# A change to a kernel

A Trainium2 kernel in raw Bass. Each change is traced through the code before it is run; then its result is given, and at the end why.

## The inputs

From the reference program:

~~~python
D_MODEL = 1024
BATCH = 1
SEQ = 512
DEPTH = 1
DEC_BATCH = 8
DEC_SEQ = 1
PAST_LEN = 1024
PAGE_SIZE = 128
LRU_WIDTH = D_MODEL // 2
LRU_BLOCKS = 8
LRU_BLOCK = LRU_WIDTH // LRU_BLOCKS
CONV_WIDTH = 4
LRU_C = 8.0
N_HEADS = 8
N_KV_HEADS = 2
HEAD_DIM = 64
Q_PER_KV = N_HEADS // N_KV_HEADS
ATTN_WIDTH = N_HEADS * HEAD_DIM
KV_WIDTH = N_KV_HEADS * HEAD_DIM
WINDOW = 128
BLOCK = 128
MIX_WIDTH = LRU_WIDTH + ATTN_WIDTH
IN_WIDTH = 2 * LRU_WIDTH + ATTN_WIDTH + 2 * KV_WIDTH
SPLITS = (LRU_WIDTH, 2 * LRU_WIDTH, 2 * LRU_WIDTH + ATTN_WIDTH, 2 * LRU_WIDTH + ATTN_WIDTH + KV_WIDTH)
N_GROUPS = 4
EXPERTS_PER_GROUP = 8
N_EXPERTS = N_GROUPS * EXPERTS_PER_GROUP
TOP_K = 2
D_EXPERT = D_MODEL // 4
DEEPNORM_ALPHA = (2.0 * DEPTH) ** 0.25
DEEPNORM_BETA = (8.0 * DEPTH) ** -0.25
LN_EPS = 1e-5
RMS_EPS = 1e-6
kernel_name = 'hymba_rglru_swa_sink_hier_moe_deepnorm_step'
~~~

The reference program's inputs, by name, type and shape:

~~~text
x_prompt: float32 [1, 512, 1024]
x_sample: float32 [8, 1, 1024]
c_prompt: float32 [1, 1024]
c_sample: float32 [8, 1024]
state_conv: float32 [1, 8, 3, 512]
state_h: float32 [1, 8, 512]
cache_k: float32 [1, 8, 128, 2, 64]
cache_v: float32 [1, 8, 128, 2, 64]
w_ada: float32 [1, 1024, 6144]
b_ada: float32 [1, 6144]
w_in: float32 [1, 1024, 1792]
conv_w: float32 [1, 4, 512]
conv_b: float32 [1, 512]
w_rg_a: float32 [1, 8, 64, 64]
b_rg_a: float32 [1, 8, 64]
w_rg_x: float32 [1, 8, 64, 64]
b_rg_x: float32 [1, 8, 64]
lru_lambda: float32 [1, 512]
sinks: float32 [1, 8]
g_lru: float32 [1, 512]
g_attn: float32 [1, 512]
w_out: float32 [1, 1024, 1024]
ln1_g: float32 [1, 1024]
ln1_b: float32 [1, 1024]
w_group: float32 [1, 1024, 4]
b_group: float32 [1, 4]
w_router: float32 [1, 4, 1024, 8]
b_router: float32 [1, 4, 8]
w_gate: float32 [1, 32, 1024, 256]
w_up: float32 [1, 32, 1024, 256]
w_down: float32 [1, 32, 256, 1024]
ln2_g: float32 [1, 1024]
ln2_b: float32 [1, 1024]
~~~

## The kernel

This version passes the check below. Parts that the changes do not touch are left out, as marked.

~~~python
import concourse.bass as bass
from concourse import mybir
from contextlib import ExitStack
F32 = mybir.dt.float32
BF16 = mybir.dt.bfloat16
I32 = mybir.dt.int32
U32 = mybir.dt.uint32
ALU = mybir.AluOpType
ACT = mybir.ActivationFunctionType
AX = mybir.AxisListType
P = 128
D = 1024
KD = D // P
T = 512
NS = 8
NT = T + NS
TT = T // P
HALF = 256
NC = NS + 1
W = 512
FW = W // P
INW = 1792
CW = 4
LB = 64
NH, NKV, HD = 8, 2, 64
G = NH // NKV
WIN = 128
NG, EPG, NE = 4, 8, 32
DE = 256
CAP = 64
NPAIR = NE // 2
MAXSTEP = (2 * NT + (CAP - 1) * NPAIR) // CAP
RING = 4
AHEAD = RING - 1
TURNS = (MAXSTEP + RING - 1) // RING
MINTURNS = NPAIR // RING
NSTEP = RING * TURNS + RING
ALPHA = 2.0 ** 0.25
LN_EPS = 1e-5
RMS_EPS = 1e-6
SCALE = HD ** -0.5
NEG = -1e30
NOWHERE = 1 << 20
CONV = T + CW - 1 + NS * CW
XC = CONV - (CW - 1)
S0 = T + CW - 1
XH = XC // 2
def build(nc, A, O):
    ctx = ExitStack()
    with ctx:
# ... lines 51 to 57 left out
        def place(name, shape, off, dt=F32):
            return nc.alloc_sbuf_tensor_at(name, shape, dt, offset=off)
        def row(name, shape, region, off, dt=F32):
            return place(name, shape, at[region] + off, dt)
        def small(name, shape, dt=F32):
            n = 1
            for s in shape[1:]:
                n *= s
            n *= 2 if dt == BF16 else 4
            t = place(name, shape, small_at[0], dt)
            small_at[0] += (n + 31) // 32 * 32
            assert small_at[0] <= nc.sbuf_usable_end, small_at
            return t
        late_at = [27648]
        def late(name, shape, dt=F32):
            n = 4
            for d in shape[1:]:
                n *= d
            t = row(name, shape, "w", late_at[0], dt)
            late_at[0] += (n + 31) // 32 * 32
            assert late_at[0] <= size["w"]
            return t
# ... lines 80 to 93 left out
        X = row("X", [P, RING, D], "w", 0)
        XT = row("XT", [P, 2, KD, P], "w", 16384)
        silu_g = row("silu_g", [P, DE], "w", 24576)
        z = row("z", [P, DE], "w", 25600)
        zT = row("zT", [P, 2, P], "w", 26624)
        yo = row("yo", [P, RING, D], "y", 0)
# ... lines 100 to 129 left out
        PT = row("PT", [P, 2, NKV, G * P], "r", 80064)
# ... lines 131 to 136 left out
        LGT = row("LGT", [NG + NE, NT], "r", 90112)
        rs = row("rs", [P, 264], "r", 96448)
        gb = row("gb", [P, D], "r", 67584)
        EXW = 2 * KD * DE + 2 * D
        GU = 2 * KD * DE
        SETS = 3
        wex = [row("wex0", [P, 2, EXW], "r", 0), row("wex1", [P, 2, EXW], "r", 8 * EXW), row("wex2", [P, 2, EXW], "x", 0)]
        yy = row("yy", [P, TT + 1, 2, D], "r", 0)
        ff = row("ff", [P, 2, D], "r", 81920)
# ... lines 146 to 189 left out
        LG = row("LG", [P, TT + 1, NG + NE], "y", 11776)
        le = row("le", [P, TT + 1, NE], "y", 12512)
        cand = row("cand", [P, TT + 1, NE], "y", 13152)
        eq = row("eq", [P, TT + 1, NE], "y", 13792)
        gt = row("gt", [P, 4, TT + 1, NG], "y", 14432)
        col = late("col", [P, 8, TT + 1])
        rk = late("rk", [P, (TT + 1) * 2, NE])
        spair = late("spair", [P, NSTEP])
        rank_i = late("rank_i", [P, 2, TT + 1, 2], I32)
        third = late("third", [P, NSTEP], I32)
        place_i = late("place_i", [P, NSTEP], I32)
        wneed = late("wneed", [P, 2, NSTEP], I32)
        turns = late("turns", [P, 2], I32)
        idx_all = late("idx_all", [P, NSTEP, 2], I32)
        gidx = late("gidx", [P, RING], I32)
        sidx = late("sidx", [P, RING], I32)
        mark = small("mark", [P, 1])
        B = [ctx.enter_context(nc.psum_tensor(f"B{i}", [P, 512], F32)) for i in range(8)]
        m_dram = nc.dram_tensor("m_dram", (NC, 6, D), F32).ap()
        h_dram = nc.dram_tensor("h_dram", (NT, D), F32).ap()
        x1_dram = nc.dram_tensor("x1_dram", (NT, D), F32).ap()
        y_dram = nc.dram_tensor("y_dram", (2 * NT, D), F32).ap()
        table = nc.dram_tensor("table", (2 * NSTEP * CAP, 2), I32).ap()
        def sem(name):
            return ctx.enter_context(nc.semaphore(name))
        c_in, x_in, small_in, kv_in, brow_in, wrg_in = (sem(n) for n in ("c_in", "x_in", "small_in", "kv_in", "brow_in", "wrg_in"))
        ada_in = [sem(f"ada_in{i}") for i in range(4)]
        ada2_in = [sem(f"ada2_in{i}") for i in range(4)]
        win_in = [sem(f"win_in{i}") for i in range(3)]
        wout_in, mod_in, smod_in, lnp_in, wr_in = (sem(n) for n in ("wout_in", "mod_in", "smod_in", "lnp_in", "wr_in"))
        w_in = [sem(f"w_in{i}") for i in range(SETS)]
        down_in = ada_in[:SETS]
        consts, kz_zero = sem("consts"), sem("kz_zero")
        csil_ready, cT_ps, cT_ready = sem("csil_ready"), sem("cT_ps"), sem("cT_ready")
        xT_ps, xT_v, xT_a, xs_ps = sem("xT_ps"), sem("xT_v"), sem("xT_a"), sem("xs_ps")
        small_ps, small_ready = sem("small_ps"), sem("small_ready")
        ada_used, m_ready, m_stored = sem("ada_used"), sem("m_ready"), sem("m_stored")
        mT_ps, mT_ready = sem("mT_ps"), sem("mT_ready")
        h_v, h_a = sem("h_v"), sem("h_a")
        win_ps, zin_ready = sem("win_ps"), sem("zin_ready")
        xc_ready, gate_ps, gate_tanh, decay_ready = sem("xc_ready"), sem("gate_ps"), sem("gate_tanh"), sem("decay_ready")
        bnorm_ready, broot_ready, lru_done, gelu_ready = sem("bnorm_ready"), sem("broot_ready"), sem("lru_done"), sem("gelu_ready")
        sp_exp, ylru = sem("sp_exp"), sem("ylru")
        kv_ready, q_ready = sem("kv_ready"), sem("q_ready")
        vt_ps, vt_ready = sem("vt_ps"), sem("vt_ready")
        kcT_ps, kcT_ready, qz_ready, ss_ps = sem("kcT_ps"), sem("kcT_ready"), sem("qz_ready"), sem("ss_ps")
        snb_ready, sexp_done, sP_ready, sPT_ps, sPT_ready, sO_ps, sO_stored = (sem(n) for n in (
            "snb_ready", "sexp_done", "sP_ready", "sPT_ps", "sPT_ready", "sO_ps", "sO_stored"))
        S_ps, S_masked, nb_ready, exp_done, rden_ready, P_ready, Pv_ready = (sem(n) for n in (
            "S_ps", "S_masked", "nb_ready", "exp_done", "rden_ready", "P_ready", "Pv_ready"))
        PT_ps, PT_ready, O_ps, O_stored = (sem(n) for n in ("PT_ps", "PT_ready", "O_ps", "O_stored"))
        sq_ready, ss_sum_ps, ms_ready, rs_ready, rT_ready = (sem(n) for n in (
            "sq_ready", "ss_sum_ps", "ms_ready", "rs_ready", "rT_ready"))
        yg_ready, L_ps, A_ps, L_ready, A_used = (sem(n) for n in (
            "yg_ready", "L_ps", "A_ps", "L_ready", "A_used"))
        var_ready, std_ready, norm_ready, xhat_ready, x1_ready, h2_ready = (sem(n) for n in (
            "var_ready", "std_ready", "norm_ready", "xhat_ready", "x1_ready", "h2_ready"))
        h2_stored, x1_stored = [sem("h2_stored0"), sem("h2_stored1")], sem("x1_stored")
        h2T_ps, h2T_v, h2T_a, lgT_ps, lgT_ready, lg_ps = (sem(n) for n in (
            "h2T_ps", "h2T_v", "h2T_a", "lgT_ps", "lgT_ready", "lg_ps"))
        top_ready, top_exp, hot_ready, rank_ps, rows_ready, slot_ready = (sem(n) for n in (
            "top_ready", "top_exp", "hot_ready", "rank_ps", "rows_ready", "slot_ready"))
        tab_init, tab_done, count_ps, steps_ready = (sem(n) for n in (
            "tab_init", "tab_done", "count_ps", "steps_ready"))
        idx_in, idx_ready = sem("idx_in"), sem("idx_ready")
        X_in = [sem(f"X_in{j}") for j in range(RING)]
        XT_ps, XT_v, XT_a, gu_ps, silu_done, z_ready, zT_ps, zT_ready, y_ps, y_v, y_a = (sem(n) for n in (
            "XT_ps", "XT_v", "XT_a", "gu_ps", "silu_done", "z_ready", "zT_ps", "zT_ready", "y_ps", "y_v", "y_a"))
        y_out = [sem(f"y_out{j}") for j in range(RING)]
        experts_done, yy_in, out_ready, out_done = sem("experts_done"), [sem(f"yy_in{i}") for i in range(TT + 1)], sem("out_ready"), [sem("out_done0"), sem("out_done1")]
        y0_ready, ysum_ready, gated, scaled = (sem(n) for n in ("y0_ready", "ysum_ready", "gated", "scaled"))
        state_done, cache_done = sem("state_done"), sem("cache_done")
        dve_step, act_step, pool_step = sem("dve_step"), sem("act_step"), sem("pool_step")
        ORDER = [0, 8, 1, 9, 2, 10, 3, 11, 12, 13, 4, 5, 6, 7]
        WCH = [0, 4, 1, 5, 6, 2, 3]
        GELU_AT, K_AT = 10, 8
        LAST = [max(q for q in range(len(ORDER)) if ORDER[q] // 2 == c) for c in WCH]
        HALVES = [(0, HALF), (HALF, NT - HALF)]
        TILES = [(t, P) for t in range(TT)] + [(TT, NS)]
        block = ctx.enter_context(nc.Block())
        def pair_rows(ap):
            return ap.rearrange("(p k) n -> p k n", k=KD)
        wg_d = A["w_gate"][0].rearrange("e (p k) f -> e p k f", k=KD)
        wu_d = A["w_up"][0].rearrange("e (p k) f -> e p k f", k=KD)
        wd_d = A["w_down"][0].rearrange("e (p k) d -> e p k d", k=2)
        @block.sync
        def _(sp):
            sp.dma_start(crow[0:NS, :], A["c_sample"][:, :]).then_inc(c_in, 16)
            sp.dma_start(crow[NS:NC, :], A["c_prompt"][:, :]).then_inc(c_in, 16)
            sp.dma_start(x_tok[:, 0:TT, :], A["x_prompt"][0].rearrange("(t p) d -> p t d", p=P)).then_inc(x_in, 16)
            sp.dma_start(x_tok[0:NS, TT, :], A["x_sample"].rearrange("b s d -> (b s) d")).then_inc(x_in, 16)
            wa = A["w_ada"][0].rearrange("(p k) n -> p k n", k=KD)
            for j in range(KD):
                if j >= 4:
                    sp.wait_ge(ada_used, j - 3)
                sp.dma_start(ada[:, j % 4, :], wa[:, j, 0:2048]).then_inc(ada_in[j % 4], 16)
            wi = pair_rows(A["w_in"][0])
            for n, c in enumerate(WCH):
                if n >= 3:
                    sp.wait_ge(win_ps, 2 * (LAST[n - 3] + 1))
                sp.dma_start(win[:, n % 3, :, :], wi[:, :, c * 256:(c + 1) * 256]).then_inc(win_in[n % 3], 16)
                if n == 3:
                    sp.dma_start(kc[:, :, :], A["cache_k"][0].rearrange("b w k d -> w b (k d)")).then_inc(kv_in, 16)
                    sp.dma_start(vc[:, :, :], A["cache_v"][0].rearrange("b w k d -> w b (k d)")).then_inc(kv_in, 16)
                    sp.dma_start(brt[0:NG, :], A["b_group"].rearrange("a g -> g a")).then_inc(kv_in, 16)
                    sp.dma_start(brt[NG:NG + NE, :], A["b_router"][0].rearrange("g (e a) -> (g e) a", a=1)).then_inc(kv_in, 16)
                    for o, a in ((8, "cache_k"), (9, "cache_v")):
                        sp.dma_start(O[o][0, :, 0:WIN - 1].rearrange("b w k d -> b w (k d)"),
                                      A[a][0, :, 1:WIN].rearrange("b w k d -> b w (k d)")).then_inc(cache_done, 16)
                    sp.dma_start(O[6][0, :, 0:CW - 2, :], A["state_conv"][0, :, 1:CW - 1, :]).then_inc(cache_done, 16)
            def load_expert(e, p, q, parts=(True, True)):
                got = w_in[p % SETS]
                to = wex[p % SETS]
                if isinstance(e, int):
                    g, u_, d = (w[e].rearrange("p k f -> p (k f)") for w in (wg_d, wu_d, wd_d))
                else:
                    g, u_, d = (w[bass.ds(e, 1)].rearrange("a p k f -> p (a k f)") for w in (wg_d, wu_d, wd_d))
                if parts[0]:
                    sp.dma_start(to[:, q, 0:KD * DE], g).then_inc(got, 16)
                    sp.dma_start(to[:, q, KD * DE:GU], u_).then_inc(got, 16)
                if parts[1]:
                    sp.dma_start(to[:, q, GU:EXW], d).then_inc(down_in[p % SETS], 16)
            md = m_dram.rearrange("i a n -> i (a n)")
            def store_modulation(r, rows_):
                sp.wait_ge(m_ready, 2 * r)
                for g in range(4):
                    c0 = r * 2048 + g * 512
                    sp.dma_start(md[:, c0:c0 + 512], rows_[32 * g:32 * g + NC, :]).then_inc(m_stored, 16)
            store_modulation(1, m_sb[:, 1, :])
            sp.wait_ge(ylru, FW)
            sp.wait_ge(m_stored, 16 * 4)
# ... lines 321 to 362 left out
            def load_pair(i, j):
                last_step = sp.value_load(pend_i[0:1, bass.ds(SETS * i + (j - SETS), 1)], min_val=1, max_val=MAXSTEP)
                for half, done in enumerate((gu_ps, y_ps)):
                    sp.wait_ge(done, last_step)
                    for q in range(2):
                        load_expert(2 * SETS * i + (2 * j + q), j, q, (half == 0, half == 1))
# ... lines 369 to 373 left out
            last_step = sp.value_load(pend_i[0:1, NPAIR - 2:NPAIR - 1], min_val=1, max_val=MAXSTEP)
            sp.wait_ge(y_ps, last_step)
            sp.dma_start(mod[:, 0, :], m_dram[NS:NC, 5, :].broadcast_to((P, D))).then_inc(lnp_in, 16)
            sp.dma_start(smod[:, 3, :], m_dram[0:NS, 5, :]).then_inc(lnp_in, 16)
# ... lines 378 to 391 left out
        def _(pool):
            steps = [0]
            def link(ins):
                steps[0] += 1
                ins.then_inc(pool_step, 1)
                pool.wait_ge(pool_step, steps[0])
            def step(ins):
                steps[0] += 1
                ins.then_inc(pool_step, 1)
# ... lines 401 to 500 left out
            def counted(*values):
                values = [v if isinstance(v, int) else pool.to_reg(v) for v in values]
                pool.wait_ge(tab_init, 16)
                return values if len(values) > 1 else values[0]
            def gather(j, s, n):
                pool.tensor_copy(gidx[:, j:j + 1], idx_all[:, bass.ds(s, 1), 0]).then_inc(idx_ready, 1)
                pool.wait_ge(idx_ready, counted(n + 1))
                pool.indirect_dma_start(X[:, j, :], None, h_dram[:, :],
                                        bass.IndirectOffsetOnAxis(ap=gidx[:, j:j + 1], axis=0),
                                        bounds_check=NT - 1, oob_is_err=False).then_inc(X_in[j], 16)
            def scatter(j, s):
                outputs = counted(s + 1)
                pool.wait_ge(y_v, outputs)
                pool.wait_ge(y_a, outputs)
                pool.tensor_copy(sidx[:, j:j + 1], idx_all[:, bass.ds(s, 1), 1]).then_inc(idx_ready, 1)
                pool.wait_ge(idx_ready, counted(AHEAD + 2 * s + 2))
                pool.indirect_dma_start(y_dram[:, :], bass.IndirectOffsetOnAxis(ap=sidx[:, j:j + 1], axis=0),
                                        yo[:, j, :], None, bounds_check=2 * NT - 1,
                                        oob_is_err=False).then_inc(y_out[j], 16)
            def turn(i, peeled):
                for j in range(RING):
                    s = RING * i + j
                    if not (peeled and j == 0):
                        pool.wait_ge(XT_ps, counted(2 * s))
                    gather((j + AHEAD) % RING, s + AHEAD, AHEAD + 2 * s)
                    scatter(j, s)
# ... lines 527 to 542 left out
            def gate2(t, n):
                f = yy[0:n, t, 0, :]
                pool.wait_ge(ysum_ready, t + 1)
                pool.tensor_tensor(f, f, mod[:, 0, :] if t < TT else smod[0:NS, 3, :], ALU.mult).then_inc(gated, 1)
            def bias2(t, n):
                pool.wait_ge(scaled, t + 1)
                if t >= 2:
                    pool.wait_ge(out_done[t % 2], 16 * (t // 2))
                pool.tensor_tensor(yout[0:n, t % 2, :], yy[0:n, t, 0, :], mod[0:n, 4, :], ALU.add).then_inc(out_ready, 1)
# ... lines 552 to 557 left out
        def _(act):
            steps = [0]
            def link(ins):
                steps[0] += 1
                ins.then_inc(act_step, 1)
                act.wait_ge(act_step, steps[0])
            act.wait_ge(c_in, 32)
            act.activation(csil[:, :], crow[:, :], ACT.Silu).then_inc(csil_ready, 1)
            act.dma_start(prm[0:16, :], A["conv_w"][0].rearrange("k (f p) -> (k f) p", p=P)).then_inc(small_in, 16)
            for n, a in enumerate(("conv_b", "b_rg_a", "b_rg_x", "lru_lambda", "g_lru", "g_attn")):
# ... lines 568 to 601 left out
            def copy_cached_keys():
                for n in range(2):
                    act.wait_ge(kcT_ps, n + 1)
                    act.activation(kbT[:, 4 * n:4 * n + 4, 0:WIN], B[6 + n][:, :].rearrange("p (b w) -> p b w", w=WIN),
                                   ACT.Copy).then_inc(kcT_ready, 1)
            def sample_exponentials():
                act.wait_ge(snb_ready, 1)
                for n in range(2):
                    act.activation(sv[:, 3, n:n + 1], sink_s[:, 0:1], ACT.Exp, bias=sv[:, 2, n:n + 1]).then_inc(sexp_done, 1)
                for n in range(2):
                    act.activation(ps[:, n, :], ps[:, n, :], ACT.Exp, scale=SCALE, bias=sv[:, 2, n:n + 1],
                                   accum_out=sv[:, 4, n:n + 1]).then_inc(sexp_done, 1)
# ... lines 614 to 653 left out
            for f in range(FW):
                act.activation(sq[:, f, :], yT[:, f, :], ACT.Square).then_inc(sq_ready, 1)
            def exps(b):
                keys = slice(0, 2 * P) if b else slice(P, 2 * P)
                act.wait_ge(nb_ready, 2 * (b + 1))
                act.activation(es[:, b % 2, :], es[:, b % 2, :], ACT.Exp).then_inc(exp_done, 1)
                for h in range(NH):
                    act.activation(Pm[b % 3][:, h, keys], Pm[b % 3][:, h, keys], ACT.Exp, scale=SCALE,
                                   bias=nb[:, b % 2, h:h + 1], accum_out=sums[:, b % 2, h:h + 1]).then_inc(exp_done, 1)
            def pt_count(b):
                return 0 if b == 0 else 2 + 4 * (b - 1)
            def evacuate_PT(b):
                first = pt_count(b)
                kbs = (0, 1) if b else (1,)
                for n, (kb, kv) in enumerate((kb, kv) for kv in range(NKV) for kb in kbs):
                    act.wait_ge(PT_ps, first + n + 1)
                    if b and n == 0:
                        act.wait_ge(O_ps, b)
                    act.activation(PT[:, kb, kv, :], B[4 + n % 2][:, :], ACT.Copy).then_inc(PT_ready, 1)
            for b in range(TT + 1):
                if b < TT:
                    exps(b)
                if b >= 1:
                    evacuate_PT(b - 1)
            act.wait_ge(sO_stored, 2)
            act.wait_ge(O_stored, 2 * TT)
            for f in range(FW, 2 * FW):
                act.activation(sq[:, f, :], yT[:, f, :], ACT.Square).then_inc(sq_ready, 1)
            act.wait_ge(ms_ready, 1)
            act.activation(rs[:, :], rs[:, :], ACT.Sqrt).then_inc(rs_ready, 1)
            def mixer_out(t, n):
                act.wait_ge(L_ps, t + 1)
                if t >= 2:
                    act.wait_ge(x1_ready, t - 1)
                for c in range(2):
                    src = B[c][:, :] if t < TT else B[0][32 * c:32 * c + n, :]
                    act.activation(u[0:n, t % 2, c * 512:(c + 1) * 512], src, ACT.Copy, scale=rT[0:n, t, 0:1]).then_inc(L_ready, 1)
            def xhat(t, n):
                act.wait_ge(var_ready, t + 1)
                act.activation(st1[0:n, 1:2], st1[0:n, 0:1], ACT.Sqrt).then_inc(std_ready, 1)
                act.wait_ge(norm_ready, t + 1)
                act.activation(u[0:n, t % 2, :], u[0:n, t % 2, :], ACT.Identity, scale=st1[0:n, 2:3],
                               bias=st1[0:n, 3:4]).then_inc(xhat_ready, 1)
            def copy_h2T(t, n):
                act.wait_ge(h2T_ps, 2 * t + 2)
                act.activation(h2T[:, 4:8, t * P:t * P + n], B[5][:, :].rearrange("p (k m) -> p k m", m=P)[:, :, 0:n], ACT.Copy).then_inc(h2T_a, 1)
            act.wait_ge(rT_ready, 3)
            for i in range(TT + 2):
                if i <= TT:
                    mixer_out(*TILES[i])
                    xhat(*TILES[i])
                if i >= 1:
                    copy_h2T(*TILES[i - 1])
            act.wait_ge(top_ready, 1)
            act.activation(gt[:, 1, :, :], gt[:, 0, :, :], ACT.Exp).then_inc(top_exp, 1)
            act.wait_ge(top_ready, 2)
            act.activation(col[:, 5, :], col[:, 4, :], ACT.Exp).then_inc(top_exp, 1)
            def copy_XT(s, n):
                act.wait_ge(XT_ps, 2 * n + 2)
                act.activation(XT[:, s % 2, 4:8, :], B[1][:, :].rearrange("p (k m) -> p k m", m=P), ACT.Copy).then_inc(XT_a, 1)
            def turn(i, peeled):
                for j in range(RING):
                    n = RING * i + j
                    act.wait_ge(gu_ps, n + 1)
                    act.activation(silu_g[:, :], B[2 + j % 2][:, 0:DE], ACT.Silu).then_inc(silu_done, 1)
                    act.wait_ge(zT_ps, n + 1)
                    act.activation(zT[:, :, :], B[4][:, 0:2 * P].rearrange("p (k m) -> p k m", m=P), ACT.Copy).then_inc(zT_ready, 1)
                    copy_XT(j + 1, n + 1)
                    act.wait_ge(y_ps, n + 1)
                    if not peeled:
                        act.wait_ge(y_out[j], 16 * i)
                    act.activation(yo[:, j, 512:D], B[6][:, :], ACT.Copy).then_inc(y_a, 1)
            copy_XT(0, 0)
            turn(0, True)
            with act.Fori(1, MINTURNS) as i:
                turn(i, False)
            nturns = act.value_load(turns[0:1, 0:1], min_val=MINTURNS, max_val=TURNS)
            with act.Fori(MINTURNS, TURNS) as i:
                with act.If(nturns > i):
                    turn(i, False)
            def first_output(t, n):
                act.wait_ge(yy_in[t], 32)
                act.activation(yy[0:n, t, 0, :], yy[0:n, t, 0, :], ACT.Copy, scale=wt[0:n, t, 0:1]).then_inc(y0_ready, 1)
            def xhat2(t, n):
                act.wait_ge(var_ready, TT + 2 + t)
                act.activation(st1[0:n, 1:2], st1[0:n, 0:1], ACT.Sqrt).then_inc(std_ready, 1)
                act.wait_ge(norm_ready, TT + 2 + t)
                act.activation(yy[0:n, t, 0, :], yy[0:n, t, 0, :], ACT.Identity, scale=st1[0:n, 2:3],
                               bias=st1[0:n, 3:4]).then_inc(xhat_ready, 1)
            for t in range(3):
                first_output(*TILES[t])
            for t in range(TT + 1):
                xhat2(*TILES[t])
                if t + 3 <= TT:
                    first_output(*TILES[t + 3])
        @block.vector
        def _(dve):
            steps = [0]
            def link(ins):
                steps[0] += 1
                ins.then_inc(dve_step, 1)
                dve.wait_ge(dve_step, steps[0])
            def step(ins):
                steps[0] += 1
                ins.then_inc(dve_step, 1)
            def settle():
                dve.wait_ge(dve_step, steps[0])
            dve.wait_ge(cT_ps, 1)
            dve.wait_ge(consts, 3)
            dve.tensor_copy(cT[:, :, 0:NC], B[7][:, 0:KD * 16].rearrange("p (k c) -> p k c", c=16)[:, :, 0:NC]).then_inc(cT_ready, 1)
            for k in range(0, KD, 2):
                dve.wait_ge(xT_ps, k + 1)
                dve.tensor_copy(hT[:, k, 0:T], B[k % 4][:, :]).then_inc(xT_v, 1)
            dve.wait_ge(xs_ps, 1)
            dve.tensor_copy(hT[:, :, T:NT], B[6][:, 0:KD * NS].rearrange("p (k b) -> p k b", b=NS)).then_inc(xT_v, 1)
            dve.wait_ge(small_ps, 1)
            dve.tensor_copy(par[:, :], B[5][:, 0:40]).then_inc(small_ready, 1)
            dve.tensor_copy(stT[:, :, :], B[5][:, 64:64 + FW * 32].rearrange("p (f c) -> p f c", c=32)).then_inc(small_ready, 1)
            dve.wait_ge(small_ready, 2)
            lam = par[:, 28:32]
            link(dve.tensor_scalar(spt[:, 1, :], lam, -1.0, None, ALU.mult))
            dve.tensor_tensor(spt[:, 0, :], spt[:, 1, :], lam, ALU.max).then_inc(small_ready, 1)
            link(dve.tensor_scalar(spt[:, 2, :], lam, -1.0, 0.0, ALU.mult, ALU.max))
            dve.wait_ge(sp_exp, 1)
            link(dve.tensor_scalar(spt[:, 3, :], spt[:, 1, :], 2.0, None, ALU.add))
            link(dve.reciprocal(spt[:, 3, :], spt[:, 3, :]))
            link(dve.tensor_tensor(spt[:, 3, :], spt[:, 3, :], spt[:, 1, :], ALU.mult))
            link(dve.tensor_tensor(spt[:, 1, :], spt[:, 3, :], spt[:, 3, :], ALU.mult))
# ... lines 782 to 794 left out
            def modulation(r):
                dve.wait_ge(ada_used, KD * (r + 1))
                if r != 1:
                    dve.wait_ge(brow_in, 16 * (4 if r == 0 else 8))
                bank, bias, to = (B[7], b_row2, m_sb2) if r == 2 else (B[4], b_row[:, r, :], m_sb[:, r, :])
                link(dve.tensor_tensor(to[:, :], bank[:, :], bias[:, :], ALU.add))
                plus = {0: (64, 128), 1: (0, 64), 2: (0, 128)}[r]
                for p0 in range(plus[0], plus[1], 64):
                    dve.tensor_scalar(to[p0:p0 + 64, :], to[p0:p0 + 64, :], 1.0, None, ALU.add).then_inc(m_ready, 1)
# ... lines 804 to 860 left out
            def times_gate(f):
                dve.wait_ge(gelu_ready, 2 * (f + 1))
                dve.tensor_tensor(yT[:, f, :], yT[:, f, :], gel[:, f, :], ALU.mult).then_inc(ylru, 1)
# ... lines 864 to 909 left out
            def denominators(b):
                dve.wait_ge(exp_done, (NH + 1) * (b + 1))
                if b >= 2:
                    dve.wait_ge(P_ready, G * (b - 1))
                link(dve.tensor_tensor(sums[:, b % 2, :], sums[:, b % 2, :], es[:, b % 2, :], ALU.add))
                dve.reciprocal(rden[:, b % 2, :], sums[:, b % 2, :]).then_inc(rden_ready, 1)
                dve.wait_ge(rden_ready, b + 1)
                keys = slice(0, 2 * P) if b else slice(P, 2 * P)
                for h in range(G):
                    dve.tensor_scalar(Pm[b % 3][:, h, keys], Pm[b % 3][:, h, keys], rden[:, b % 2, h:h + 1], None,
                                      ALU.mult).then_inc(Pv_ready, 1)
            def store_O(b):
                dve.wait_ge(O_ps, b + 1)
                for kv in range(NKV):
                    for half in range(2):
                        i = dve.tensor_copy(yT[64 * half:64 * half + 64, FW + 2 * kv:FW + 2 * kv + 2, b * P:(b + 1) * P],
                                            B[6][64 * kv:64 * kv + 64, :].rearrange("p (g q) -> p g q", q=P)[:, half::2, :])
                        if half:
                            i.then_inc(O_stored, 1)
                        else:
                            step(i)
# ... lines 931 to 970 left out
            def layer_norm_stats(src, n, i):
                for c in range(2):
                    step(dve.bn_stats(bn[0:n, c, :], src[:, c * 512:(c + 1) * 512]))
                settle()
                link(dve.bn_aggr(mv[0:n, :], bn[0:n, :, :].rearrange("p a b -> p (a b)")))
                dve.tensor_scalar(st1[0:n, 0:1], mv[0:n, 1:2], LN_EPS, None, ALU.add).then_inc(var_ready, 1)
                dve.wait_ge(std_ready, i + 1)
                link(dve.reciprocal(st1[0:n, 2:3], st1[0:n, 1:2]))
                dve.scalar_tensor_tensor(out=st1[0:n, 3:4], in0=mv[0:n, 0:1], scalar=-1.0, in1=st1[0:n, 2:3],
                                         op0=ALU.mult, op1=ALU.mult).then_inc(norm_ready, 1)
# ... lines 981 to 993 left out
            def modulate2(t, n):
                scale = mod[:, 1, :] if t < TT else smod[0:NS, 1, :]
                shift = mod[:, 2, :] if t < TT else smod[0:NS, 2, :]
                dve.wait_ge(xhat_ready, t + 1)
                if t >= 2:
                    dve.wait_ge(h2_stored[t % 2], 16 * (t // 2))
                    dve.wait_ge(h2T_ps, 2 * (t - 1))
                link(dve.tensor_tensor(h2[0:n, t % 2, :], u[0:n, t % 2, :], scale, ALU.mult))
                dve.tensor_tensor(h2[0:n, t % 2, :], h2[0:n, t % 2, :], shift, ALU.add).then_inc(h2_ready, 1)
            def copy_h2T(t, n):
                dve.wait_ge(h2T_ps, 2 * t + 1)
                dve.tensor_copy(h2T[:, 0:4, t * P:t * P + n], B[4][:, :].rearrange("p (k m) -> p k m", m=P)[:, :, 0:n]).then_inc(h2T_v, 1)
# ... lines 1006 to 1019 left out
            def per_tile(v, n):
                return v.rearrange("p (t a) -> p t a", a=1).broadcast_to((P, TT + 1, n))
            def numbers(n):
                return iota_e[:, 0:n].rearrange("p (a n) -> p a n", a=1).broadcast_to((P, TT + 1, n))
            def first_of(value, best, n, out):
                e_, c_ = eq[:, :, 0:n], cand[:, :, 0:n]
                link(dve.tensor_tensor(e_, value, per_tile(best, n), ALU.is_equal))
                link(dve.scalar_tensor_tensor(out=c_, in0=e_, scalar=-1024.0, in1=numbers(n), op0=ALU.mult, op1=ALU.add))
                link(dve.tensor_reduce(col[:, 6, :], c_, AX.X, ALU.min))
                link(dve.tensor_tensor(out, c_, per_tile(col[:, 6, :], n), ALU.is_equal))
# ... lines 1030 to 1036 left out
            first_of(LG[:, :, 0:NG], col[:, 0, :], NG, gt[:, 2, :, :])
            link(dve.tensor_scalar(gt[:, 3, :, :], gt[:, 2, :, :], 1.0, -NEG, ALU.subtract, ALU.mult))
            for e in range(EPG):
                step(dve.tensor_tensor(le[:, :, e::EPG], LG[:, :, NG + e::EPG], gt[:, 3, :, :], ALU.add))
            settle()
            link(dve.tensor_reduce(col[:, 1, :], le[:, :, :], AX.X, ALU.max))
            first_of(le[:, :, :], col[:, 1, :], NE, oh[:, :, 0, :])
            link(dve.scalar_tensor_tensor(out=le[:, :, :], in0=oh[:, :, 0, :], scalar=2 * NEG, in1=le[:, :, :], op0=ALU.mult, op1=ALU.add))
            link(dve.tensor_reduce(col[:, 2, :], le[:, :, :], AX.X, ALU.max))
            first_of(le[:, :, :], col[:, 2, :], NE, oh[:, :, 1, :])
            dve.tensor_tensor(hot[:, :, :], oh[:, :, 0, :], oh[:, :, 1, :], ALU.add).then_inc(hot_ready, 1)
            dve.tensor_tensor(col[:, 4, :], col[:, 2, :], col[:, 1, :], ALU.subtract).then_inc(top_ready, 1)
            dve.wait_ge(count_ps, 1)
            link(dve.tensor_reduce(pmax[:, :], B[5][:, 0:NE].rearrange("p (a b) -> p a b", b=2), AX.X, ALU.max))
            link(dve.tensor_scalar(pnum_i[:, 0, :], pmax[:, :], 1.0, float(CAP - 1), ALU.max, ALU.add))
            link(dve.tensor_scalar(pnum_i[:, 1, :], pnum_i[:, 0, :], 6, None, ALU.arith_shift_right))
            link(dve.tensor_copy(pnum[:, :], pnum_i[:, 1, :]))
            link(dve.tensor_tensor_scan(pend[:, :], ones[:, 0:NPAIR], pnum[:, :], 0.0, ALU.mult, ALU.add))
            step(dve.tensor_copy(pend_i[:, :], pend[:, :]))
            link(dve.tensor_tensor(pmax[:, :], pend[:, :], pnum[:, :], ALU.subtract))
            for h in range(2):
                step(dve.tensor_scalar(pbase[:, :, h], pmax[:, :], float(h * NSTEP * CAP), None, ALU.add))
            settle()
            link(dve.tensor_tensor(ohb[:, :, :], oh[:, :, :, :].rearrange("p t c e -> p (t c) e"),
                                   pbase[:, :, :].rearrange("p (a n) h -> p a (n h)", a=1).broadcast_to((P, (TT + 1) * 2, NE)), ALU.mult))
            link(dve.tensor_reduce(base_of[:, :, :].rearrange("p t c -> p (t c)"), ohb[:, :, :], AX.X, ALU.add))
            dve.wait_ge(rank_ps, 1)
            for c in range(2):
                step(dve.tensor_tensor(rk[:, c::2, :], oh[:, :, c, :], B[7][:, 0:(TT + 1) * NE].rearrange("p (t e) -> p t e", e=NE), ALU.mult))
            settle()
            link(dve.tensor_reduce(rank[:, :, :].rearrange("p t c -> p (t c)"), rk[:, :, :], AX.X, ALU.add))
            link(dve.tensor_copy(rank_i[:, 0, :, :], rank[:, :, :]))
            link(dve.tensor_scalar(rank_i[:, 1, :, :], rank_i[:, 0, :, :], 6, None, ALU.arith_shift_right))
            link(dve.scalar_tensor_tensor(out=base_of[:, :, :], in0=rank[:, :, :], scalar=float(NSTEP), in1=base_of[:, :, :],
                                          op0=ALU.mult, op1=ALU.add))
            dve.scalar_tensor_tensor(out=slot[:, :, :], in0=rank_i[:, 1, :, :], scalar=float(1 - CAP * NSTEP), in1=base_of[:, :, :],
                                     op0=ALU.mult, op1=ALU.add).then_inc(slot_ready, 1)
            dve.wait_ge(top_exp, 2)
            link(dve.tensor_reduce(col[:, 3, :], gt[:, 1, :, :], AX.X, ALU.add))
            link(dve.scalar_tensor_tensor(out=col[:, 7, :], in0=col[:, 5, :], scalar=1.0, in1=col[:, 3, :], op0=ALU.add, op1=ALU.mult))
            link(dve.reciprocal(wt[:, :, 0], col[:, 7, :]))
            step(dve.tensor_tensor(wt[:, :, 1], wt[:, :, 0], col[:, 5, :], ALU.mult))
            dve.wait_ge(rows_ready, 3)
            link(dve.tensor_tensor(past[:, :, :], sgrid[:, :, :],
                                   pend[:, :].rearrange("p (a n) -> p a n", a=1).broadcast_to((P, NSTEP, NPAIR)), ALU.is_ge))
            link(dve.tensor_reduce(spair[:, :], past[:, :, :], AX.X, ALU.add))
            link(dve.tensor_scalar(spair[:, :], spair[:, :], float(NPAIR - 1), None, ALU.min))
            link(dve.tensor_scalar(third[:, :], spair[:, :], 11.0, None, ALU.mult))
            link(dve.tensor_scalar(third[:, :], third[:, :], 5, None, ALU.arith_shift_right))
            step(dve.scalar_tensor_tensor(out=place_i[:, :], in0=third[:, :], scalar=float(-SETS), in1=spair[:, :],
                                          op0=ALU.mult, op1=ALU.add))
            step(dve.tensor_scalar(wneed[:, 0, :], third[:, :], 64.0, 64.0, ALU.mult, ALU.add))
            step(dve.tensor_scalar(wneed[:, 1, :], third[:, :], 32.0, 80.0, ALU.mult, ALU.add))
            link(dve.tensor_scalar(turns[:, 1:2], pend[:, NPAIR - 1:NPAIR], float(RING - 1), None, ALU.add))
            dve.tensor_scalar(turns[:, 0:1], turns[:, 1:2], 2, None, ALU.arith_shift_right).then_inc(steps_ready, 1)
            dve.wait_ge(steps_ready, 1)
            def copy_XT(s, n):
                dve.wait_ge(XT_ps, 2 * n + 1)
                dve.tensor_copy(XT[:, s % 2, 0:4, :], B[0][:, :].rearrange("p (k m) -> p k m", m=P)).then_inc(XT_v, 1)
            def turn(i, peeled):
                for j in range(RING):
                    n = RING * i + j
                    dve.wait_ge(silu_done, n + 1)
                    if not (peeled and j == 0):
                        dve.wait_ge(zT_ps, n)
                    dve.tensor_tensor(z[:, :], silu_g[:, :], B[2 + j % 2][:, DE:2 * DE], ALU.mult).then_inc(z_ready, 1)
                    copy_XT(j + 1, n + 1)
                    dve.wait_ge(y_ps, n + 1)
                    if not peeled:
                        dve.wait_ge(y_out[j], 16 * i)
                    dve.tensor_copy(yo[:, j, 0:512], B[5][:, :]).then_inc(y_v, 1)
            copy_XT(0, 0)
            turn(0, True)
            with dve.Fori(1, MINTURNS) as i:
                turn(i, False)
            nturns = dve.value_load(turns[0:1, 0:1], min_val=MINTURNS, max_val=TURNS)
            with dve.Fori(MINTURNS, TURNS) as i:
                with dve.If(nturns > i):
                    turn(i, False)
            dve.wait_ge(lnp_in, 96)
            def second_output(t, n):
                dve.wait_ge(y0_ready, t + 1)
                f = yy[0:n, t, 0, :]
                dve.scalar_tensor_tensor(out=f, in0=yy[0:n, t, 1, :], scalar=wt[0:n, t, 1:2], in1=f,
                                         op0=ALU.mult, op1=ALU.add).then_inc(ysum_ready, 1)
            def residual2(t, n):
                dve.wait_ge(gated, t + 1)
                f = yy[0:n, t, 0, :]
                link(dve.scalar_tensor_tensor(out=f, in0=x_tok[0:n, t, :], scalar=ALPHA, in1=f, op0=ALU.mult, op1=ALU.add))
                layer_norm_stats(f, n, TT + 1 + t)
            def scale2(t, n):
                dve.wait_ge(xhat_ready, TT + 2 + t)
                f = yy[0:n, t, 0, :]
                dve.tensor_tensor(f, f, mod[0:n, 3, :], ALU.mult).then_inc(scaled, 1)
            second_output(*TILES[0])
            for t in range(TT + 1):
                if t < TT:
                    second_output(*TILES[t + 1])
                residual2(*TILES[t])
                if t >= 1:
                    scale2(*TILES[t - 1])
            scale2(*TILES[TT])
        @block.tensor
        def _(pe):
            pe.wait_ge(consts, 2)
            pe.wait_ge(csil_ready, 1)
            for k in range(KD):
                last = pe.transpose(B[7][:, 16 * k:16 * k + NC], csil[:, k::KD], ident[0:NC, 0:NC])
            last.then_inc(cT_ps, 1)
            def modulation(chunks):
                for j in chunks:
                    r, k = j // KD, j % KD
                    if r == 1 and k == 0:
                        pe.wait_ge(m_ready, r)
                    if j >= 3 * KD - 4:
                        pe.wait_ge(ada_in[j % 4], 48)
                    elif r:
                        pe.wait_ge(ada2_in[j % 4], 16 * ((j - KD) // 4 + 1))
                    else:
                        pe.wait_ge(ada_in[j % 4], 16 * (j // 4 + 1))
                    for g in range(4):
                        last = pe.matmul(B[7 if r == 2 else 4][32 * g:32 * g + 32, :], cT[:, k, :], ada[:, j % 4, g * 512:(g + 1) * 512],
                                         start=(k == 0), stop=(k == KD - 1))
                    last.then_inc(ada_used, 1)
            pe.wait_ge(cT_ready, 1)
            for k in range(KD):
                if k % 3 == 0:
                    modulation([k // 3])
                if k == 0:
# ... lines 1166 to 1189 left out
            def evacuated(q):
                if q < K_AT and q % 2 == 0:
                    pe.wait_ge(zin_ready, 3 * (q // 2 + 1))
                elif q < K_AT:
                    pe.wait_ge(q_ready, 2 * (q // 2 + 1))
                elif q < GELU_AT:
                    pe.wait_ge(kv_ready, 2 * (q - K_AT + 1))
                else:
                    pe.wait_ge(gelu_ready, 2 * (q - GELU_AT + 1))
# ... lines 1199 to 1216 left out
            def lru_gate(f, g):
                pe.wait_ge(xc_ready, f + 1)
                if f == 0:
                    pe.wait_ge(wrg_in, 16 * 4)
                    pe.wait_ge(mT_ready, 4)
                for h in range(2):
                    if 2 * f + g:
                        pe.wait_ge(gate_tanh, 4 * f + 2 * (g - 1) + h + 1)
                    pe.matmul(B[6 + h][:, 0:XH], wrg[:, g, f, :], xc[:, f % 3, h * XH:(h + 1) * XH],
                              start=True, stop=True).then_inc(gate_ps, 1)
# ... lines 1227 to 1239 left out
            def cached_keys():
                pe.wait_ge(vt_ready, 4)
                pe.wait_ge(kv_in, 16 * 4)
                for b in range(NS):
                    last = pe.transpose(B[6 + b // 4][:, (b % 4) * P:(b % 4 + 1) * P], kc[:, b, :], ident[:, :])
                    if b % 4 == 3:
                        last.then_inc(kcT_ps, 1)
            def sample_scores():
                pe.wait_ge(kcT_ready, 2)
                pe.wait_ge(qz_ready, 5)
                for b in range(NS):
                    j = b % 4
                    c0 = (b // 4) * (WIN + 1)
                    last = pe.matmul(B[5][32 * j:32 * j + 32, c0:c0 + WIN + 1], qz[:, b, :], kbT[:, b, :], start=True, stop=True)
                last.then_inc(ss_ps, 1)
# ... lines 1255 to 1266 left out
            def scores(b):
                k0 = max(0, b - 1) * P
                kn = (b + 1) * P - k0
                for p in range(NH // 2):
                    if b:
                        pe.wait_ge(S_masked, NH * (b - 1) + 2 * p + 2)
                    pe.matmul(B[p][:, 0:2 * kn], qT[:, p, b * P:(b + 1) * P], kTz[:, p // 2, :, k0:k0 + kn],
                              start=True, stop=True).then_inc(S_ps, 1)
            def pt_count(b):
                return 0 if b == 0 else 2 + 4 * (b - 1)
# ... lines 1277 to 1322 left out
            def first_lru_part(c):
                for f in range(FW):
                    last = pe.matmul(B[c][:, :], yT[:, f, 0:P], wout[:, f, c * 512:(c + 1) * 512], start=(f == 0), stop=(f == FW - 1))
                if c:
                    last.then_inc(L_ps, 1)
# ... lines 1328 to 1362 left out
                                j = 2 * g + c
                                last = pe.matmul(B[0][32 * j:32 * j + n, :], yT[:, FW * g + f, T:NT],
                                                 wout[:, FW * g + f, c * 512:(c + 1) * 512], start=(f == 0), stop=(f == FW - 1))
                    last.then_inc(L_ps, 1)
            def transpose_h2(t, n):
                pe.wait_ge(h2_ready, t + 1)
                if t == 0:
                    pe.wait_ge(rT_ready, 3)
                else:
                    pe.wait_ge(h2T_v, t)
                    pe.wait_ge(h2T_a, t)
                for k in range(KD):
                    last = pe.transpose(B[4 + k // 4][:, (k % 4) * P:(k % 4) * P + n], h2[0:n, t % 2, k::KD], ident[0:n, 0:n])
                    if k % 4 == 3:
                        last.then_inc(h2T_ps, 1)
            def logits(bank, c0, cn):
                for k in range(KD):
                    last = pe.matmul(B[bank][0:NG + NE, 0:cn], wr[:, k, :], h2T[:, k, c0:c0 + cn], start=(k == 0), stop=(k == KD - 1))
                last.then_inc(lgT_ps, 1)
            for i in range(TT + 2):
                if i <= TT:
                    project_out(*TILES[i])
                if i == TT:
                    pe.wait_ge(m_ready, 4)
                    pe.wait_ge(wr_in, 16 * 5)
                    pe.wait_ge(O_stored, 2 * TT)
                    pe.wait_ge(sO_stored, 2)
                    pe.wait_ge(h2T_v, TT - 1)
                    pe.wait_ge(h2T_a, TT - 1)
                    logits(6, 0, T - P)
                if i >= 1:
                    transpose_h2(*TILES[i - 1])
            pe.wait_ge(h2T_v, TT + 1)
            pe.wait_ge(h2T_a, TT + 1)
            logits(7, T - P, P + NS)
            pe.wait_ge(lgT_ready, 2)
            for t, n in TILES:
                last = pe.transpose(B[6][0:n, t * (NG + NE):(t + 1) * (NG + NE)], LGT[:, t * P:t * P + n], ident[0:NG + NE, 0:NG + NE])
            last.then_inc(lg_ps, 1)
            pe.wait_ge(hot_ready, 1)
            for t, n in TILES:
                last = pe.matmul(B[5][:, 0:NE], ones_bf[0:n, :], hot[0:n, t, :], start=(t == 0), stop=(t == TT))
            last.then_inc(count_ps, 1)
            for t in range(TT + 1):
                for t2 in range(t):
                    pe.matmul(B[7][:, t * NE:(t + 1) * NE], ones_bf[:, :], hot[:, t2, :], start=(t2 == 0), stop=False)
                last = pe.matmul(B[7][:, t * NE:(t + 1) * NE], tri[:, :], hot[:, t, :], start=(t == 0), stop=True)
            last.then_inc(rank_ps, 1)
            def transpose_X(j, i, half):
                for k in range(4 * half, 4 * half + 4):
                    last = pe.transpose(B[half][:, (k % 4) * P:(k % 4 + 1) * P], X[:, j, k::KD], ident[:, :])
                last.then_inc(XT_ps, 1)
            def turn(i, peeled):
                for j in range(RING):
                    n = RING * i + j
                    place = pe.value_load(place_i[0:1, bass.ds(n, 1)], min_val=0, max_val=SETS - 1)
                    need = pe.value_load(wneed[0:1, 0, bass.ds(n, 1)], min_val=64, max_val=64 * NPAIR)
                    need_down = pe.value_load(wneed[0:1, 1, bass.ds(n, 1)], min_val=80, max_val=32 * NPAIR + 48)
                    pe.wait_ge(XT_v, n + 1)
                    pe.wait_ge(XT_a, n + 1)
                    for pl in range(SETS):
                        with pe.If(place == pl):
                            pe.wait_ge(w_in[pl], need)
                            for k in range(KD):
                                for q in range(2):
                                    gu = wex[pl][:, q, 0:GU].rearrange("p (c k f) -> p c k f", c=2, k=KD)
                                    last = pe.matmul(B[2 + j % 2][64 * q:64 * q + 64, :], XT[:, j % 2, k, 64 * q:64 * q + 64],
                                                     gu[:, :, k, :], start=(k == 0), stop=(k == KD - 1))
                            last.then_inc(gu_ps, 1)
                    pe.wait_ge(X_in[(j + 1) % RING], 16 * i + 16 + (16 if j == RING - 1 else 0))
                    transpose_X((j + 1) % RING, i, 0)
                    pe.wait_ge(z_ready, n + 1)
                    for k in range(2):
                        last = pe.transpose(B[4][:, k * P:(k + 1) * P], z[:, k::2], ident[:, :])
                    last.then_inc(zT_ps, 1)
                    transpose_X((j + 1) % RING, i, 1)
                    pe.wait_ge(zT_ready, n + 1)
                    if not (peeled and j == 0):
                        pe.wait_ge(y_v, n)
                        pe.wait_ge(y_a, n)
                    for pl in range(SETS):
                        with pe.If(place == pl):
                            pe.wait_ge(down_in[pl], need_down)
                            for k in range(2):
                                for c in range(2):
                                    for q in range(2):
                                        dn = GU + k * D + c * 512
                                        last = pe.matmul(B[5 + c][64 * q:64 * q + 64, :], zT[:, k, 64 * q:64 * q + 64],
                                                         wex[pl][:, q, dn:dn + 512], start=(k == 0), stop=(k == 1))
                            last.then_inc(y_ps, 1)
            pe.wait_ge(steps_ready, 1)
            pe.wait_ge(X_in[0], 16)
            transpose_X(0, 0, 0)
            transpose_X(0, 0, 1)
            turn(0, True)
            with pe.Fori(1, MINTURNS) as i:
                turn(i, False)
            nturns = pe.value_load(turns[0:1, 0:1], min_val=MINTURNS, max_val=TURNS)
            with pe.Fori(MINTURNS, TURNS) as i:
                with pe.If(nturns > i):
                    turn(i, False)
_INS = ["x_prompt", "x_sample", "c_prompt", "c_sample", "state_conv", "state_h", "cache_k", "cache_v", "w_ada", "b_ada",
        "w_in", "conv_w", "conv_b", "w_rg_a", "b_rg_a", "w_rg_x", "b_rg_x", "lru_lambda", "sinks", "g_lru", "g_attn",
        "w_out", "ln1_g", "ln1_b", "w_group", "b_group", "w_router", "b_router", "w_gate", "w_up", "w_down",
        "ln2_g", "ln2_b"]
_OUTS = [(1, T, D), (NS, 1, D), (1, 1, CW - 1, W), (1, 1, W), (1, 1, WIN, NKV, HD), (1, 1, WIN, NKV, HD),
         (1, NS, CW - 1, W), (1, NS, W), (1, NS, WIN, NKV, HD), (1, NS, WIN, NKV, HD)]
def kernel(**inputs):
    import numpy as np
    import concourse.bacc as bacc
    from concourse.bass_utils import run_bass_kernel_spmd
    nc = bacc.Bacc("TRN2", target_bir_lowering=False, num_devices=1)
    arrays, A, O = {}, {}, []
    for name in _INS:
        a = np.ascontiguousarray(inputs[name])
        arrays[f"in_{name}"] = a
        A[name] = nc.dram_tensor(f"in_{name}", a.shape, mybir.dt.from_np(a.dtype), kind="ExternalInput").ap()
    for i, shape in enumerate(_OUTS):
        O.append(nc.dram_tensor(f"out_{i}", shape, F32, kind="ExternalOutput").ap())
    build(nc, A, O)
    r = run_bass_kernel_spmd(nc, [arrays], core_ids=[0])
    return tuple(r.results[0][f"out_{i}"] for i in range(len(_OUTS)))
~~~

## The check

Each version is built for the chip and then run in the instruction-level simulator with its race detector on. The run must end, and the outputs must be finite and agree with the reference within bounds. A version can fail by a data race, a semaphore race, a deadlock, NaN or inf, wrong values, a read of memory that it has not written, or a refusal by the build. The simulator fills memory that was never written with NaN and refuses most reads of bytes that still belong to an earlier tile. The race detector takes semaphore waits and drains, with what follows from them, as order. Queue order serves between TensorE's matmuls and transposes, except in the row-tile case below; on another engine it does not order a compute instruction's write after an earlier compute instruction's read, whatever the distance. It also counts as data races, when nothing orders them, two engines on one PSUM bank and 32-partition quadrant, reads included; two matmuls from different row tiles of one tiling mode into one bank and quadrant; and two Pool instructions in which different Q7 cores both read or both write the same 16 partitions, the cores being counted from each operand's start partition. A wait on an engine's compute instruction covers its earlier compute instructions. Most reads of SBUF or PSUM bytes last written under another tensor's name are refused, padding included.

## Change 1, to the kernel above

~~~diff
--- before.py
+++ after.py
@@ -253,8 +253,8 @@
             "tab_init", "tab_done", "count_ps", "steps_ready"))
         idx_in, idx_ready = sem("idx_in"), sem("idx_ready")
         X_in = [sem(f"X_in{j}") for j in range(RING)]
-        XT_ps, XT_v, XT_a, gu_ps, silu_done, z_ready, zT_ps, zT_ready, y_ps, y_v, y_a = (sem(n) for n in (
-            "XT_ps", "XT_v", "XT_a", "gu_ps", "silu_done", "z_ready", "zT_ps", "zT_ready", "y_ps", "y_v", "y_a"))
+        XT_ps, XT_v, XT_a, g_ps, gu_ps, silu_done, z_ready, zT_ps, zT_ready, y_ps, y_v, y_a = (sem(n) for n in (
+            "XT_ps", "XT_v", "XT_a", "g_ps", "gu_ps", "silu_done", "z_ready", "zT_ps", "zT_ready", "y_ps", "y_v", "y_a"))
         y_out = [sem(f"y_out{j}") for j in range(RING)]
         experts_done, yy_in, out_ready, out_done = sem("experts_done"), [sem(f"yy_in{i}") for i in range(TT + 1)], sem("out_ready"), [sem("out_done0"), sem("out_done1")]
         y0_ready, ysum_ready, gated, scaled = (sem(n) for n in ("y0_ready", "ysum_ready", "gated", "scaled"))
@@ -714,8 +714,8 @@
             def turn(i, peeled):
                 for j in range(RING):
                     n = RING * i + j
-                    act.wait_ge(gu_ps, n + 1)
-                    act.activation(silu_g[:, :], B[2 + j % 2][:, 0:DE], ACT.Silu).then_inc(silu_done, 1)
+                    act.wait_ge(g_ps, n + 1)
+                    act.activation(silu_g[:, :], B[2][:, 0:DE], ACT.Silu).then_inc(silu_done, 1)
                     act.wait_ge(zT_ps, n + 1)
                     act.activation(zT[:, :, :], B[4][:, 0:2 * P].rearrange("p (k m) -> p k m", m=P), ACT.Copy).then_inc(zT_ready, 1)
                     copy_XT(j + 1, n + 1)
@@ -1097,9 +1097,10 @@
                 for j in range(RING):
                     n = RING * i + j
                     dve.wait_ge(silu_done, n + 1)
+                    dve.wait_ge(gu_ps, n + 1)
                     if not (peeled and j == 0):
                         dve.wait_ge(zT_ps, n)
-                    dve.tensor_tensor(z[:, :], silu_g[:, :], B[2 + j % 2][:, DE:2 * DE], ALU.mult).then_inc(z_ready, 1)
+                    dve.tensor_tensor(z[:, :], silu_g[:, :], B[3][:, 0:DE], ALU.mult).then_inc(z_ready, 1)
                     copy_XT(j + 1, n + 1)
                     dve.wait_ge(y_ps, n + 1)
                     if not peeled:
@@ -1423,12 +1424,14 @@
                     for pl in range(SETS):
                         with pe.If(place == pl):
                             pe.wait_ge(w_in[pl], need)
-                            for k in range(KD):
-                                for q in range(2):
-                                    gu = wex[pl][:, q, 0:GU].rearrange("p (c k f) -> p c k f", c=2, k=KD)
-                                    last = pe.matmul(B[2 + j % 2][64 * q:64 * q + 64, :], XT[:, j % 2, k, 64 * q:64 * q + 64],
-                                                     gu[:, :, k, :], start=(k == 0), stop=(k == KD - 1))
-                            last.then_inc(gu_ps, 1)
+                            for c in range(2):
+                                for k in range(KD):
+                                    for q in range(2):
+                                        w = wex[pl][:, q, (c * KD + k) * DE:(c * KD + k + 1) * DE]
+                                        last = pe.matmul(B[2 + c][64 * q:64 * q + 64, 0:DE],
+                                                         XT[:, j % 2, k, 64 * q:64 * q + 64], w,
+                                                         start=(k == 0), stop=(k == KD - 1))
+                                last.then_inc(gu_ps if c else g_ps, 1)
                     pe.wait_ge(X_in[(j + 1) % RING], 16 * i + 16 + (16 if j == RING - 1 else 0))
                     transpose_X((j + 1) % RING, i, 0)
                     pe.wait_ge(z_ready, n + 1)
~~~

### Trace

1. The diff, hunk by hunk.
 - Semaphores: a new `g_ps` is created beside `gu_ps`.
 - ScalarE `turn`: the wait moves from `gu_ps` to `g_ps`; the Silu reads `B[2][:, 0:DE]` instead of `B[2 + j % 2][:, 0:DE]`.
 - VectorE `turn`: a new wait `gu_ps >= n + 1`; the multiply reads `B[3][:, 0:DE]` instead of `B[2 + j % 2][:, DE:2 * DE]`.
 - TensorE `turn`: one 512-wide chain into a bank alternating by step becomes two 256-wide chains, gate into B[2], up into B[3]; `g_ps` follows c = 0 and `gu_ps` follows c = 1.

2. Weight slices. The old view was `"p (c k f) -> p c k f"` with c=2, k=KD, so element (c,k,f) sits at (c*KD+k)*DE+f. The new slice `(c * KD + k) * DE:(c * KD + k + 1) * DE` is the same run. For c=0, k=0 it is 0:256; for c=1, k=7 it is 3840:4096 = GU. `load_expert` writes gate to 0:KD*DE = 0:2048 and up to 2048:4096. Gate lands in B[2], up in B[3]; values match. The Python name `w` is local to `turn`; no printed line of `turn` needs another `w`. Since `w` is assigned in `turn` only, other functions keep theirs.

3. Operand legality. The output is `B[2 + c][64q:64q+64, 0:256]`, fp32, 1 KiB, within one bank. The stationary operand is XT [128, 64], the moving operand [128, 256], both from partition 0. Output start partitions 0 and 64 are column tiles of one row tile, as before; K = 128 in both, so no differing row tiles arise.

4. Accumulation bits. Per bank, q=0 writes quadrants 0-1 and q=1 quadrants 2-3. Each chain starts at k=0 with start, which clears only its own quadrants in its own bank. The q chains interleave in different quadrants, and B[2] and B[3] are different banks. No clear hits an open group.

5. Reuse of B[2], step n to n+1. Formerly the bank alternated, so there was a two-step distance; now step n+1's gate chain writes B[2] that the Silu of step n reads. Question: does TensorE wait for that Silu before step n+1's first matmul? In step n TensorE runs `pe.wait_ge(z_ready, n + 1)` before the z transposes. The increment n+1 of `z_ready` comes from VectorE's multiply of step n, issued after `dve.wait_ge(silu_done, n + 1)`, and `silu_done` n+1 is the Silu of step n completing. So z_ready >= n+1 implies that the Silu finished. The step n+1 matmuls come later in TensorE program order. Run: n=0, z_ready 1 implies silu_done 1; TensorE at n=1 writes B[2] only after that. In the middle, n=5 needs z_ready 6. At the last step nothing further writes B[2]. Ordered.

6. Reuse of B[3]. The multiply of step n reads B[3] and itself increments `z_ready` on completion; TensorE waits on n+1 before going on to step n+1. The up chain of n+1 follows. That covers the read, and the bank's collision rule with it.

7. Concurrent banks inside a step. The Silu reads B[2] after `g_ps >= n+1`, while TensorE is writing B[3] for c=1. Different banks; the Trainium skill's PSUM page says that a collision needs the same bank and quadrant, and different banks run clean. VectorE reads B[3] after `gu_ps >= n+1`, and by then ScalarE has left B[2] or at worst reads elsewhere. During VectorE's read TensorE does `transpose_X(..., 0)` into B[0], then waits. B[0] is read by VectorE's `copy_XT`, unchanged.

8. Does the first use of B[2] and B[3] follow earlier users? Earlier, step 0 wrote B[2] and step 1 B[3]; now B[3] is first written in step 0. Earlier readers of B[3] include the attention masks after `scores(b)` for p=3, left out in part, and possibly the residue of xT copies (`B[k % 4]`). Before step 0, TensorE waits `steps_ready >= 1`, incremented by VectorE at the end of routing, so all earlier VectorE reads are done. ScalarE: the printed Silu wait chain shows `Pm` exps reading SBUF. `mixer_out` reads `B[c]`, c in 0,1, and all those L_ready reads precede LN work that VectorE consumed. Other readers of B[3] on ScalarE lie in the phases before projection and routing; routing depends on h2 for every tile, downstream of those phases, and ScalarE's `top_exp` waits cover its earlier compute instructions: VectorE waits `top_exp >= 2` before `steps_ready`, and a wait on a compute instruction covers its engine's earlier compute instructions. Closed.

9. `silu_g` reuse. The Silu of step n+1 writes `silu_g`, which the multiply of step n reads. Now the Silu waits only on `g_ps >= n+2`. That increment comes from the c=0 chain of step n+1, issued after TensorE passed `z_ready >= n+1`, so the multiply of step n has completed. The write is ordered.

10. `z` and `zT` reuse. The multiply waits `zT_ps >= n` as before. The zT copy of n+1 waits `zT_ps`, after which TensorE's step n down chain is earlier in its queue. Untouched.

11. Who else waits on `gu_ps`? `load_pair` waits `gu_ps >= last_step` before overwriting the gate and up weights of a slot. `gu_ps` follows c=1, issued last; matmuls complete in program order, so it covers the gate chain too. Had it followed c=0, the up weights could be overwritten. The Pool queue in `turn` waits on `XT_ps`, not `gu_ps`. XT's reuse: `copy_XT(j+1, n+1)` on VectorE writes slot (j+1)%2. Its readers were step n-1's chains. VectorE issues it after `silu_done` n+1 and gu_ps n+1, both beyond step n-1; ScalarE's copy follows `zT_ps >= n+1`, again later than step n's chains.

12. Counts and deadlock. Per step exactly one `place == pl` branch runs, giving one `g_ps` and one `gu_ps`. ScalarE's waits are n+1 on g_ps; VectorE's on gu_ps n+1. In the loops n is `RING * i + j` with register i, and `gu_ps` with n+1 was already waited on with such a value on ScalarE; VectorE already waits `y_ps, n + 1`. TensorE never waits for ScalarE between c=0 and c=1, so no cycle. At n=0: g_ps=1, Silu runs, gu_ps=1, multiply, z_ready=1, transposes.

13. Semaphore budget and registers. One more semaphore is taken out of the 256 on the core, of which some are reserved. Counting the named ones: roughly 45 before attention (with lists), near 50 for attention and norm, near 50 for routing, experts and outputs; about 165 in all, so one more fits. Instruction growth is sixteen more matmuls per slot in TensorE, with no added register loads. The increments inside `pe.If` stay in the branch.

14. Weighing. The riskiest new access is the gate chain of step n+1 into B[2], without bank alternation, after the Silu of step n; `pe.wait_ge(z_ready, n + 1)`, fed by a multiply that waited on `silu_done`, closes it. The B[3] read is closed by the same wait and the added `dve.wait_ge(gu_ps, n + 1)`. No fault remains in the printed lines; the forecast is a pass.

Verdict before the run: it passes the check (chance of passing: 91 in 100).

### Result

The version passed the check.

## Why change 1 passed

A near version failed with a data race:

~~~text
PsumBankConflict: PSUM bank conflict (core 0): Activation READ(B2) and the earlier PE WRITE(B2) both use PSUM bank 2, partitions 0-31, and nothing orders them: the earlier instruction is PE instruction #745 and engine Activation is only synchronized with PE instructions through #734.
Prior Instruction I-3566 :  PE Matmult out=[dt.float32@B2_set+256:[[512, 64], [1, 256]]] in=[dt.float32@wex0_110_set+3328:[[12288, 128], [1, 256]], dt.float32@XT_64_set+640:[[2048, 128], [1, 64]]] start_tensor_calc=False stop_tensor_calc=False tile_size=(128, 64) tile_position=(0, 0) 
[cut]
~~~

From that version to this one:

~~~diff
--- before.py
+++ after.py
@@ -716,5 +716,5 @@
                     n = RING * i + j
                     act.wait_ge(g_ps, n + 1)
-                    act.activation(silu_g[:, :], B[2 + j % 2][:, 0:DE], ACT.Silu).then_inc(silu_done, 1)
+                    act.activation(silu_g[:, :], B[2][:, 0:DE], ACT.Silu).then_inc(silu_done, 1)
                     act.wait_ge(zT_ps, n + 1)
                     act.activation(zT[:, :, :], B[4][:, 0:2 * P].rearrange("p (k m) -> p k m", m=P), ACT.Copy).then_inc(zT_ready, 1)
@@ -1101,5 +1101,5 @@
                     if not (peeled and j == 0):
                         dve.wait_ge(zT_ps, n)
-                    dve.tensor_tensor(z[:, :], silu_g[:, :], B[2 + j % 2][:, DE:2 * DE], ALU.mult).then_inc(z_ready, 1)
+                    dve.tensor_tensor(z[:, :], silu_g[:, :], B[3][:, 0:DE], ALU.mult).then_inc(z_ready, 1)
                     copy_XT(j + 1, n + 1)
                     dve.wait_ge(y_ps, n + 1)
@@ -1429,5 +1429,5 @@
                                     for q in range(2):
                                         w = wex[pl][:, q, (c * KD + k) * DE:(c * KD + k + 1) * DE]
-                                        last = pe.matmul(B[2 + j % 2][64 * q:64 * q + 64, c * DE:(c + 1) * DE],
+                                        last = pe.matmul(B[2 + c][64 * q:64 * q + 64, 0:DE],
                                                          XT[:, j % 2, k, 64 * q:64 * q + 64], w,
                                                          start=(k == 0), stop=(k == KD - 1))
~~~

The early Silu is the point of danger. ScalarE now starts on `act.wait_ge(g_ps, n + 1)`, while TensorE is still issuing the sixteen up matmuls (8 k times 2 q) of c = 1. The two are safe only because `B[2 + c]` puts gate in B[2] and up in B[3].

The near version kept `B[2 + j % 2]` with columns `c * DE:(c + 1) * DE`, so both halves shared one bank. Its message names the Activation read of B2 and a PE write at `B2_set+256`. The weight offset 3328 is (1*8 + 5)*256, which is c = 1, k = 5: an up matmul that `g_ps` does not cover. Disjoint columns do not help. The PSUM page makes bank and 32-partition quadrant the unit, and the message applies the same rule.

In the kernel before the change, one bank held both halves safely, because Silu waited on `gu_ps`, after the whole chain.

Giving up alternation is closed by `pe.wait_ge(z_ready, n + 1)`. That count comes from the multiply, which reads B[3] and had waited on `silu_done`, so both reads end before step n+1 writes either bank. The chip itself: not run.

The trace in hindsight. Steps 5 and 7 decided it: 7 put the Silu's read and the up chain in different banks, and 5 ordered the next gate chain behind `z_ready`.

Step 13 is false: "about 165 in all". The printed `sem` calls give 155 before the change and 156 after, and its own three parts add to about 145; 156 still fits.

Step 8 partly rested on left-out lines for earlier readers of B[3]. The result settles that doubt for the simulator's run only.

To carry over. When a consumer is released after only part of a matmul group, check that the matmuls still to come write another PSUM bank or quadrant; separate columns of one bank do not suffice. If bank alternation is dropped to get there, find the wait that holds the next step's first write behind the last read.
